# A change to a kernel

A Trainium2 kernel in Tile. Each change is traced through the code before it is run; then its result is given, and at the end why.

## The inputs

From the reference program:

~~~python
D_MODEL = 1024
BATCH = 1
SEQ = 1024
DEPTH = 1
MEM_LEN = 256
RET_HEADS = 4
RET_HEAD_DIM = 128
RET_WIDTH = RET_HEADS * RET_HEAD_DIM
DIFF_HEADS = 4
DIFF_HALF_DIM = 64
DIFF_V_DIM = 2 * DIFF_HALF_DIM
DIFF_WIDTH = DIFF_HEADS * DIFF_V_DIM
MIX_WIDTH = RET_WIDTH + DIFF_WIDTH
IN_COLS = 4 * RET_WIDTH + 3 * DIFF_WIDTH
MEM_HEADS = 4
MEM_HEAD_DIM = D_MODEL // MEM_HEADS
D_FF = 2816
CHUNK = 128
Q_BLOCK = 128
EPS = 1e-6
NEG_BIG = -1e30
kernel_name = "hybrid_retention_diffattn_macaron"
_drawn_inputs = setup_inputs
def setup_inputs(seed: int = 0) -> dict:
    key = jax.random.key(seed)
    ks = iter(jax.random.split(key, 40))
    def dense(fan_in, fan_out):
        return jax.random.normal(next(ks), (DEPTH, fan_in, fan_out), jnp.float32) * fan_in ** -0.5
    def gain(n):
        return 1.0 + 0.02 * jax.random.normal(next(ks), (DEPTH, n), jnp.float32)
    def small(n):
        return 0.1 * jax.random.normal(next(ks), (DEPTH, n), jnp.float32)
    return {
        "x": jax.random.normal(next(ks), (BATCH, SEQ, D_MODEL), jnp.float32),
        "mem": jax.random.normal(next(ks), (BATCH, MEM_LEN, D_MODEL), jnp.float32),
        "norm_ffn1": gain(D_MODEL),
        "ffn1_w1": dense(D_MODEL, D_FF),
        "ffn1_w3": dense(D_MODEL, D_FF),
        "ffn1_w2": dense(D_FF, D_MODEL),
        "norm_mix": gain(D_MODEL),
        "w_in": dense(D_MODEL, IN_COLS),
        "ret_norm": gain(RET_HEAD_DIM),
        "diff_q_norm": gain(DIFF_HALF_DIM),
        "diff_k_norm": gain(DIFF_HALF_DIM),
        "lambda_q1": small(DIFF_HALF_DIM),
        "lambda_k1": small(DIFF_HALF_DIM),
        "lambda_q2": small(DIFF_HALF_DIM),
        "lambda_k2": small(DIFF_HALF_DIM),
        "diff_norm": gain(DIFF_V_DIM),
        "w_out": dense(MIX_WIDTH, D_MODEL),
        "norm_mem_q": gain(D_MODEL),
        "norm_mem_kv": gain(D_MODEL),
        "mem_w_q": dense(D_MODEL, D_MODEL),
        "mem_w_kv": dense(D_MODEL, 2 * D_MODEL),
        "mem_q_norm": gain(MEM_HEAD_DIM),
        "mem_k_norm": gain(MEM_HEAD_DIM),
        "mem_w_o": dense(D_MODEL, D_MODEL),
        "norm_ffn2": gain(D_MODEL),
        "ffn2_w1": dense(D_MODEL, D_FF),
        "ffn2_w3": dense(D_MODEL, D_FF),
        "ffn2_w2": dense(D_FF, D_MODEL),
        "norm_out": gain(D_MODEL),
    }
def setup_inputs(seed=0):
    import zlib
    import numpy as np
    out = dict(_drawn_inputs(seed))
    spreads = {}
    factors = {'norm_ffn1': 5.005,
     'ret_norm': 7.787,
     'diff_q_norm': 5.885,
     'diff_k_norm': 5.821,
     'lambda_k2': 3.257,
     'diff_norm': 6.088,
     'norm_mem_q': 8.0,
     'norm_mem_kv': 8.0,
     'mem_q_norm': 8.0,
     'mem_k_norm': 8.0,
     'norm_ffn2': 8.0,
     'norm_out': 2.736}
    for name, (base, spread) in spreads.items():
        noise = np.random.default_rng([zlib.crc32(name.encode()), seed]).standard_normal(out[name].shape)
        drawn = base * np.exp(spread * noise) if base else spread * noise
        out[name] = __import__('jax').numpy.asarray(drawn.astype(out[name].dtype))
    for name, factor in factors.items():
        out[name] = (out[name] * factor).astype(out[name].dtype)
    return out
~~~

## The kernel

This version passes the check below. Parts that the changes do not touch are left out, as marked.

~~~python
from contextlib import ExitStack
from itertools import chain
import math
import numpy as np
import concourse.bass as bass
import concourse.tile as tile
from concourse import bacc, mybir
from concourse.bass_utils import run_bass_kernel_spmd
from concourse.masks import make_identity
F32 = mybir.dt.float32
F32R = mybir.dt.float32r
# ... lines 12 to 17 stand in the diff
H = 512
NK = 8
M = 256
NF = 22
CF = 2
EPS = 1e-6
LAM_INIT = 0.2
G_FFN1, G_MIX, G_MEMQ, G_MEMKV, G_FFN2, G_OUT = 0, 8, 16, 24, 32, 40
G_RET, G_DQ0, G_DQ1, G_DK, G_DN, G_MQ, G_MK = 48, 49, 50, 51, 52, 53, 55
G_N = 57
U_W13, U_W2A = 0, 44
U_FFN = 66
U_IN = 66
U_OUT = U_IN + 28
U_KV = U_OUT + 8
U_Q = U_KV + 16
U_O = U_Q + 8
U_F2 = U_O + 8
U_N = U_F2 + U_FFN
class Layer:
    def __init__(self, ctx, tc, x, mem, wts, gains, lam, ret_c, alibi, out):
        self.tc, self.nc = tc, tc.nc
        self.x_in, self.mem_in, self.wts, self.alibi, self.out = x, mem, wts, alibi, out
        self.const = ctx.enter_context(tc.tile_pool(name="const", bufs=1))
        self.wr = ctx.enter_context(tc.tile_pool(name="wr", bufs=3))
        self.wp = ctx.enter_context(tc.tile_pool(name="wp", bufs=12))
        self.ap = ctx.enter_context(tc.tile_pool(name="ap", bufs=32))
        self.tp = ctx.enter_context(tc.tile_pool(name="tp", bufs=6))
        self.sp = ctx.enter_context(tc.tile_pool(name="sp", bufs=4))
        self.dp = ctx.enter_context(tc.tile_pool(name="dp", bufs=1, space=bass.MemoryType.DRAM))
        self.pm = ctx.enter_context(tc.tile_pool(name="pm", bufs=4, space=bass.MemoryType.PSUM))
# ... lines 49 to 65 stand in the diff
        return self.pl.tile(list(shape), F32, name="big", tag="big")
    def consts(self, gains, lam, ret_c):
        nc, c = self.nc, self.const
# ... lines 69 to 77 stand in the diff
        make_identity(nc, self.ident)
        self.bd = c.tile([P, P], F32, name="bd")
        nc.vector.memset(self.bd, 0.0)
        nc.vector.memset(self.bd[0:64, 0:64], 1.0)
        nc.vector.memset(self.bd[64:128, 64:128], 1.0)
        self.lnb = c.tile([P, 1], F32, name="lnb")
        nc.vector.memset(self.lnb, -20.0 * math.log(2.0))
        pr = self.t([P, 2, 64])
        nc.vector.tensor_tensor(pr, lt[:, 0:4:2], lt[:, 1:4:2], op=ALU.mult)
# ... lines 87 to 103 stand in the diff
    def split(self, full, hi, lo):
        self.nc.scalar.copy(hi, full)
        self.flip ^= 1
        eng = self.nc.vector if self.flip else self.nc.gpsimd
        eng.tensor_tensor(lo, full, hi.bitcast(F32), op=ALU.subtract)
    def mm3(self, ps, w, x, start, stop):
        mm = self.nc.tensor.matmul
        mm(ps, w[0], x[0], start=start, stop=False)
        mm(ps, w[0], x[1], start=False, stop=False)
        mm(ps, w[1], x[0], start=False, stop=stop)
    def rstd(self, ps, n, out):
# ... lines 115 to 139 stand in the diff
        acc = None
        for x in xs:
            sq = self.a(x.shape)
            nc.scalar.activation(sq, x, AF.Square)
            if acc is None:
                acc = sq
# ... lines 146 to 165 stand in the diff
        xn = []
        for h in range(2):
            xn.append(self.scaled(self.x[h], gain))
            acc = self.squares(self.x[h])
            self.late[h] = (acc, r[:, h], None if rt is None else rt[:, 4 * h:4 * h + 4])
        return xn, r
    def due(self, h):
        if self.late[h] is not None:
# ... lines 174 to 238 stand in the diff
            for j in range(2):
                w = self.weight(U_KV + 2 * hd + j)
                ps = self.mm_ps([P, M])
                self.proj(ps, w, mn)
                if acc is not None:
                    self.stats(acc, r0, rt)
# ... lines 245 to 271 stand in the diff
            vd = self.dp.tile([P, 2, H], F32, name=f"vd{n}")
            nc.gpsimd.dma_start(out=vd, in_=vt)
            self.vd.append(vd)
    def feat(self, u, xn, evac):
        w = self.weight(u)
        for h in range(2):
            ps = self.mm_ps()
            self.proj(ps, w, xn[h])
            self.due(h)
            evac(h, ps)
            yield
    def tok(self, u, xn, evac):
        w = [self.weight(u), self.weight(u + 1)]
        for tb in range(0, 8, 2):
            ps = self.mm_ps([P, 2, 2, P])
# ... lines 287 to 293 stand in the diff
            evac(tb, ps)
            yield
    def ret_v(self, pair, xn, rt, v):
        nc = self.nc
        v += [self.a([P, 4, 2, P]) for _ in range(2)]
        def evac(tb, ps):
            m = self.sp.tile([P, 2, 2, 1], F32, name="mu", tag="mu")
            dst = v[tb // 4][:, tb % 4:tb % 4 + 2]
            for i in range(2):
                nc.scalar.activation(dst[:, i], ps[:, i], AF.Copy, scale=rt[:, tb + i:tb + i + 1])
            nc.vector.reduce_sum(m, dst, axis=AX.X)
            nc.vector.scalar_tensor_tensor(dst, m.broadcast_to([P, 2, 2, P]), -1.0 / P, dst, op0=ALU.mult, op1=ALU.add)
        yield from self.tok(U_IN + 12 + 2 * pair, xn, evac)
    def diff_v(self, pair, xn, rt, v):
        v += [self.a([P, 4, 2, P]) for _ in range(2)]
        def evac(tb, ps):
# ... lines 310 to 361 stand in the diff
        nc.scalar.copy(st[:, 0, ch[1]], kvp[:, 0, ch[0]])
        for c in range(1, 7):
            n = c + 1
            nc.vector.scalar_tensor_tensor(st[:, n // 4, ch[n]], st[:, c // 4, ch[c]], cd, kvp[:, c // 4, ch[c]],
                                           op0=ALU.mult, op1=ALU.add)
        yield
        o = self.a([P, 2, H])
        for h in range(2):
            op = self.mm_ps()
            for c in range(4 * h, 4 * h + 4):
                nc.tensor.matmul(op[:, ch[c]], v[c // 4][:, c % 4, par], sm[:, h, ch[c]], start=True, stop=c == 0)
# ... lines 373 to 381 stand in the diff
        yield
        ps = self.big_ps()
# ... lines 384 to 410 stand in the diff
        W = (ib + 1) * P
        t0 = (7 - ib) * P
        mn, sums, rr = self.s(2), self.s(2), self.s(2)
        pr = []
        for m in range(2):
            ps = self.big_ps([P, T])
            for c in range(0, W, H):
                e = min(W, c + H)
                nc.tensor.matmul(ps[:, c:e], qqk[m][:, ib // 4, ib % 4 * P:ib % 4 * P + P], k[:, c:e],
                                 start=True, stop=True)
# ... lines 421 to 428 stand in the diff
        nc.gpsimd.tensor_scalar(pr[0][:, :W], pr[0][:, :W], rr[:, 0:1], 0.0, op0=ALU.mult, op1=ALU.add)
# ... lines 430 to 446 stand in the diff
            for c in range(0, W, H):
                e = min(W, c + H)
                ps = self.mm_ps()
# ... lines 450 to 455 stand in the diff
                nc.tensor.matmul(op[:, ib % 4 * P:ib % 4 * P + P], v[jb // 4][:, jb % 4, par], at[:, jb * P:jb * P + P],
                                 start=jb == 0, stop=jb == ib)
# ... lines 458 to 484 stand in the diff
        xd = self.spill_x("m")
# ... lines 486 to 507 stand in the diff
            for kp in range(4):
                d = self.dp.tile([P, 2, H], F32, name=f"x{tag}{h}{kp}")
                self.nc.gpsimd.dma_start(out=d, in_=self.x[h][kp])
                xd.append(d)
        return xd
    def load_x(self, xd):
        for h in range(2):
            for kp in range(4):
# ... lines 516 to 518 left out
    def out_proj(self, u, os):
        ws = [self.weight(u + j) for j in range(4)]
        for h in range(2):
            for kp in range(4):
                ps = self.big_ps()
                for d in range(2):
                    for j in range(4):
                        o = os[j]
                        self.mm3(ps[:, d], self.w_of(ws[j], 2 * kp + d), (o[0][:, h], o[1][:, h]), j == 0, j == 3)
                x = self.x[h][kp]
                self.nc.vector.tensor_tensor(x, ps, x, op=ALU.add)
                yield
    def cross(self):
        xn, r = self.norm_x(G_MEMQ)
# ... lines 533 to 544 stand in the diff
        sq = [self.a([P, 2, H]) for _ in range(2)]
        for j in range(2):
            def evac(h, ps):
# ... lines 548 to 561 stand in the diff
        for i in range(2):
            t0 = (2 * tp + i) % 4 * P
            for j in range(2):
                nc.tensor.matmul(ps[:, i], q[j][:, tp // 2, t0:t0 + P], kt[:, j], start=j == 0, stop=j == 1)
        mx, sums = self.s(2), self.s(2)
        nc.vector.reduce_max(mx, ps, axis=AX.X)
# ... lines 568 to 591 stand in the diff
                ptp = self.big_ps()
            for i in range(2):
                t0 = (2 * tp + i) % 4 * P
                for m in range(2):
                    nc.tensor.transpose(ptp[:, m, t0:t0 + P], p[:, i, m * P:m * P + P], self.ident)
            if tp % 2:
                for m in range(2):
# ... lines 599 to 637 stand in the diff
def _tokens(w, cols):
    k, n = w.shape
    kb = 1024 // cols
    return (w.reshape(k // P // kb, kb, P, n // cols, cols).transpose(3, 0, 2, 1, 4)
            .reshape(n // cols * (k // P // kb), P, 1024))
def _rows(w):
    return w.reshape(w.shape[0] // P, P, w.shape[1])
def _shape_constants():
# ... lines 646 to 652 left out
    alibi = np.zeros((4, P, T), np.float32)
# ... lines 654 to 656 left out
        alibi[h] = np.where(dist >= 0, -slope * dist * 8, np.float32(-8e30))
    return ret, alibi
def kernel(**inputs):
# ... lines 660 to 662 left out
    def ffn(n):
        w13 = np.stack([_columns(w[f"{n}_w1"]), _columns(w[f"{n}_w3"])], 1).reshape(2 * NF, P, D)
        return [w13, _rows(w[f"{n}_w2"])]
# ... lines 666 to 671 left out
    wts = np.ascontiguousarray(np.concatenate(units, 0))
# ... lines 673 to 675 left out
    dq, dk = inp["diff_q_norm"][0], inp["diff_k_norm"][0]
# ... lines 677 to 680 left out
    lam = np.stack([inp[n][0] for n in ("lambda_q1", "lambda_k1", "lambda_q2", "lambda_k2")])
    ret_c, alibi = _shape_constants()
# ... lines 683 to 694 left out
~~~

## The check

Each version is built for the chip and then run in the instruction-level simulator with its race detector on. The run must end, and the outputs must be finite and agree with the reference within bounds. A version can fail by a data race, a semaphore race, a deadlock, NaN or inf, wrong values, a read of memory that it has not written, or a refusal by the build. The simulator fills memory that was never written with NaN and refuses most reads of bytes that still belong to an earlier tile. Tile gives a tile its slot at its first write; tiles of one tag take their slots in the order in which the code first writes them, while other ready work may be reordered; a deadlock over slots is found when the kernel is built.

## Change 1, to the kernel above

~~~diff
--- before.py
+++ after.py
@@ -12,6 +12,8 @@
 AF = mybir.ActivationFunctionType
 ALU = mybir.AluOpType
 AX = mybir.AxisListType
+TABLES = {AF.Silu: "silu_and_others", AF.Exp: "natural_log_exp_and_others"}
+ISSUE_ORDER = mybir.DependencyInfo(mybir.DependencyClass.NoSync, mybir.DependencyReason.DATA)
 P = 128
 T = 1024
 D = 1024
@@ -49,17 +51,16 @@
         self.pl = ctx.enter_context(tc.tile_pool(name="pl", bufs=2, space=bass.MemoryType.PSUM))
         self.flip = 0
         self.late = [None, None]
+        self.table, self.table_load, self.table_users = None, None, []
         self.consts(gains, lam, ret_c)
     def a(self, shape, dtype=F32):
-        return self.ap.tile(shape, dtype, name="a", tag="a")
+        return self.ap.tile(list(shape), dtype, name="a", tag="a")
     def w(self, shape, dtype=F32):
-        return self.wp.tile(shape, dtype, name="w", tag="w")
+        return self.wp.tile(list(shape), dtype, name="w", tag="w")
     def t(self, shape=(P, H), dtype=F32):
         return self.tp.tile(list(shape), dtype, name="t", tag="t")
     def s(self, n):
         return self.sp.tile([P, n], F32, name=f"s{n}", tag=f"s{n}")
-    def s8(self, shape):
-        return self.sp.tile(list(shape), F32, name="s8", tag="s8")
     def mm_ps(self, shape=(P, H)):
         return self.pm.tile(list(shape), F32, name="mm", tag="mm")
     def big_ps(self, shape=(P, 2, H)):
@@ -69,9 +70,9 @@
         self.g = c.tile([P, G_N], F32, name="gains")
         nc.scalar.dma_start(out=self.g, in_=gains)
         self.retc = c.tile([P, 9, P], F32, name="retc")
-        nc.scalar.dma_start(out=self.retc, in_=ret_c)
+        nc.gpsimd.dma_start(out=self.retc, in_=ret_c)
         lt = self.t([P, 4, 64])
-        nc.scalar.dma_start(out=lt, in_=lam)
+        nc.gpsimd.dma_start(out=lt, in_=lam)
         self.ones = c.tile([P, P], F32, name="ones")
         nc.vector.memset(self.ones, 1.0)
         self.ident = c.tile([P, P], F32, name="ident")
@@ -87,17 +88,29 @@
         ls = c.tile([P, 2], F32, name="lam_s")
         nc.vector.reduce_sum(ls, pr, axis=AX.X)
         le = c.tile([P, 2], F32, name="lam_e")
-        nc.scalar.activation(le, ls, AF.Exp)
+        self.act(le, ls, AF.Exp)
         self.sgn = c.tile([P, 2], F32, name="sgn")
         nc.vector.memset(self.sgn[:, 0:1], 1.0)
         nc.vector.scalar_tensor_tensor(self.sgn[:, 1:2], le[:, 1:2], -LAM_INIT, le[:, 0:1],
                                        op0=ALU.add, op1=ALU.subtract)
         nc.vector.tensor_scalar(self.g[:, G_DN:G_DN + 1], self.g[:, G_DN:G_DN + 1],
                                 1.0 - LAM_INIT, 0.0, op0=ALU.mult, op1=ALU.add)
+    def after(self, ins, others):
+        for o in others:
+            self.tc.add_manual_dep(ins.ins, o.ins.name, ISSUE_ORDER, reason="activation tables")
+    def act(self, out, in_, func, **kw):
+        kind = AF.Silu if func == AF.Silu else AF.Exp
+        users = self.table_users
+        if kind != self.table:
+            load = self.nc.scalar.preload_act_table_set(TABLES[kind])
+            self.after(load, users)
+            self.table, self.table_load, self.table_users = kind, load, []
+        ins = self.nc.scalar.activation(out, in_, func, **kw)
+        self.after(ins, [self.table_load])
+        self.table_users.append(ins)
     def weight(self, u):
-        nc = self.nc
         raw = self.wr.tile([P, 1024], F32, name="raw", tag="raw")
-        nc.sync.dma_start(out=raw, in_=self.wts[u])
+        self.nc.sync.dma_start(out=raw, in_=self.wts[u])
         hi, lo = self.w([P, 1024], F32R), self.w([P, 1024], F32R)
         self.split(raw, hi, lo)
         return hi, lo
@@ -115,25 +128,26 @@
         nc = self.nc
         w = list(ps.shape)
         size = int(np.prod(w[1:]))
-        mk = self.a if size > H else self.t if size > 8 else self.s8
-        v, l = mk(w), mk(w)
+        v, l = (self.s(size)[:, :] if size <= 8 else self.t(w) if size <= H else self.a(w) for _ in range(2))
         nc.vector.tensor_scalar(v, ps, 1.0 / n, EPS, op0=ALU.mult, op1=ALU.add)
-        nc.scalar.activation(l, v, AF.Ln, scale=2.0 ** -40)
-        nc.scalar.activation(out, l, AF.Exp, scale=-0.5, bias=self.lnb)
+        self.act(l, v, AF.Ln, scale=2.0 ** -40)
+        self.act(out, l, AF.Exp, scale=-0.5, bias=self.lnb)
         nc.scalar.activation(l, out, AF.Square)
         nc.vector.scalar_tensor_tensor(v, l, -0.5, v, op0=ALU.mult, op1=ALU.mult)
         nc.vector.scalar_tensor_tensor(out, v, 1.5, out, op0=ALU.add, op1=ALU.mult)
+    def gain(self, i):
+        return self.g[:, i:i + 1]
     def scaled(self, xs, gain):
         nc = self.nc
         got = []
-        for kp, x in enumerate(xs):
+        for x in xs:
             hi, lo = self.a(x.shape, F32R), self.a(x.shape, F32R)
-            for j in range(2):
-                gcol = self.g[:, gain + 2 * kp + j:gain + 2 * kp + j + 1]
-                nc.scalar.activation(hi[:, j], x[:, j], AF.Copy, scale=gcol)
-                nc.vector.scalar_tensor_tensor(lo[:, j], x[:, j], gcol, hi[:, j].bitcast(F32),
+            for j in range(x.shape[1]):
+                g = self.gain(gain + len(got))
+                nc.scalar.activation(hi[:, j], x[:, j], AF.Copy, scale=g)
+                nc.vector.scalar_tensor_tensor(lo[:, j], x[:, j], g, hi[:, j].bitcast(F32),
                                                op0=ALU.mult, op1=ALU.subtract)
-            got.append((hi, lo))
+                got.append((hi[:, j], lo[:, j]))
         return got
     def squares(self, xs):
         nc = self.nc
@@ -146,20 +160,21 @@
             else:
                 nc.vector.tensor_tensor(acc, acc, sq, op=ALU.add)
         return acc
+    def sums(self, ps, acc):
+        n = acc.shape[1]
+        for j in range(n):
+            self.nc.tensor.matmul(ps, self.ones, acc[:, j], start=j == 0, stop=j == n - 1)
     def stats(self, acc, r, rt=None):
-        nc = self.nc
-        width = acc.shape[2]
+        _, n, width = acc.shape
         ps = self.mm_ps([P, width])
-        for j in range(2):
-            nc.tensor.matmul(ps, self.ones, acc[:, j], start=j == 0, stop=j == 1)
+        self.sums(ps, acc)
         self.rstd(ps, D, r)
         if rt is not None:
-            n = width // P
-            ps = self.mm_ps([P, n])
-            for t in range(n):
-                for j in range(2):
-                    nc.tensor.matmul(ps[:, t:t + 1], acc[:, j, t * P:t * P + P], self.ones[:, 0:1],
-                                     start=j == 0, stop=j == 1)
+            ps = self.mm_ps([P, width // P])
+            for t in range(width // P):
+                for j in range(n):
+                    self.nc.tensor.matmul(ps[:, t:t + 1], acc[:, j, t * P:t * P + P], self.ones[:, 0:1],
+                                          start=j == 0, stop=j == n - 1)
             self.rstd(ps, D, rt)
     def norm_x(self, gain, rt=None):
         r = self.a([P, 2, H])
@@ -174,65 +189,73 @@
             self.stats(*self.late[h])
             self.late[h] = None
     @staticmethod
-    def k_of(xn, k):
-        return xn[k // 2][0][:, k % 2], xn[k // 2][1][:, k % 2]
-    @staticmethod
     def w_of(w, k, n=P):
         return w[0][:, k * n:(k + 1) * n], w[1][:, k * n:(k + 1) * n]
     def proj(self, ps, w, xn):
         for k in range(NK):
-            self.mm3(ps, self.w_of(w, k), self.k_of(xn, k), k == 0, k == NK - 1)
+            self.mm3(ps, self.w_of(w, k), xn[k], k == 0, k == NK - 1)
     def ffn(self, base, gain):
         nc = self.nc
         xn, r = self.norm_x(gain)
         prev = None
-        for c in range(NF // CF + 1):
-            gs = [None, None]
-            if c < NF // CF:
+        for c in range(NF // CF):
+            gs = [[self.a([P, CF, H], F32R) for _ in range(2)] for _ in range(2)]
+            for j in range(CF):
+                f = c * CF + j
+                w1, w3 = self.weight(base + U_W13 + 2 * f), self.weight(base + U_W13 + 2 * f + 1)
                 for h in range(2):
-                    gs[h] = (self.a([P, CF, H], F32R), self.a([P, CF, H], F32R))
-                for j in range(CF):
-                    f = c * CF + j
-                    w1, w3 = self.weight(base + U_W13 + 2 * f), self.weight(base + U_W13 + 2 * f + 1)
-                    for h in range(2):
-                        pa, pb = self.mm_ps(), self.mm_ps()
-                        self.proj(pa, w1, xn[h])
-                        self.proj(pb, w3, xn[h])
-                        self.due(h)
-                        u, g = self.t(), self.t()
-                        nc.vector.tensor_tensor(u, pa, r[:, h], op=ALU.mult)
-                        nc.scalar.activation(u, u, AF.Silu)
-                        nc.vector.tensor_tensor(g, pb, r[:, h], op=ALU.mult)
-                        nc.gpsimd.tensor_tensor(g, g, u, op=ALU.mult)
-                        self.split(g, gs[h][0][:, j], gs[h][1][:, j])
-                    if j == 0 and prev is not None:
-                        self.down(base, c - 1, prev)
-                prev = gs
-            else:
-                self.down(base, c - 1, prev)
-    def down(self, base, c, gs):
+                    pa, pb = self.mm_ps(), self.mm_ps()
+                    self.proj(pa, w1, xn[h])
+                    self.proj(pb, w3, xn[h])
+                    self.due(h)
+                    u, g = self.t(), self.t()
+                    nc.vector.tensor_tensor(u, pa, r[:, h], op=ALU.mult)
+                    self.act(u, u, AF.Silu)
+                    nc.vector.tensor_tensor(g, pb, r[:, h], op=ALU.mult)
+                    nc.gpsimd.tensor_tensor(g, g, u, op=ALU.mult)
+                    self.split(g, gs[h][0][:, j], gs[h][1][:, j])
+                if j == 0 and prev is not None:
+                    for _ in self.down(base, c - 1, prev):
+                        pass
+            prev = gs
+        return base, NF // CF - 1, prev
+    def down(self, base, c, gs, pieces=((0, 0, H), (1, 0, H))):
         w2 = [self.weight(base + U_W2A + c * CF + j) for j in range(CF)]
-        for h in range(2):
+        for h, t0, t1 in pieces:
             for kp in range(4):
-                ps = self.big_ps()
+                ps = self.big_ps()[:, :, :t1 - t0]
                 for d in range(2):
                     for j in range(CF):
-                        g = (gs[h][0][:, j], gs[h][1][:, j])
+                        g = [v[:, j, t0:t1] for v in gs[h]]
                         self.mm3(ps[:, d], self.w_of(w2[j], 2 * kp + d), g, j == 0, j == CF - 1)
-                x = self.x[h][kp]
+                x = self.x[h][kp][:, :, t0:t1]
                 self.nc.vector.scalar_tensor_tensor(x, ps, 0.5, x, op0=ALU.mult, op1=ALU.add)
-    def mem_kv(self):
-        nc = self.nc
+            yield h, t0, t1
+    def load_mem(self):
         mem = []
-        for kp in range(4):
-            m = self.a([P, 2, M])
-            nc.sync.dma_start(out=m, in_=self.mem_in[2 * kp * P:(2 * kp + 2) * P, :].rearrange("(j p) t -> p j t", p=P))
+        for q in range(2):
+            m = self.a([P, 4, M])
+            self.nc.scalar.dma_start(out=m, in_=self.mem_in[4 * q * P:4 * (q + 1) * P, :].rearrange("(j p) t -> p j t", p=P))
             mem.append(m)
+        return mem
+    def mem_kv(self, mem):
+        nc = self.nc
         mn = self.scaled(mem, G_MEMKV)
         r0 = self.t([P, M])
         rt = self.sp.tile([P, 2], F32, name="mrt", tag="mrt")
         acc = self.squares(mem)
         self.kd, self.vd = [], []
+        heads = []
+        def finish(kt, sq):
+            ps = self.mm_ps([P, M])
+            self.sums(ps, sq)
+            r = self.t([P, M])
+            self.rstd(ps, M, r)
+            for j in range(2):
+                nc.vector.scalar_tensor_tensor(kt[:, j], kt[:, j], self.gain(G_MK + j), r, op0=ALU.mult, op1=ALU.mult)
+            kd = self.dp.tile([P, 2, M], F32, name=f"kd{len(self.kd)}")
+            nc.gpsimd.dma_start(out=kd, in_=kt)
+            self.kd.append(kd)
         for hd in range(4):
             kt = self.a([P, 2, M])
             sq = self.t([P, 2, M])
@@ -245,27 +268,20 @@
                     acc = None
                 nc.vector.tensor_tensor(kt[:, j], ps, r0, op=ALU.mult)
                 nc.scalar.activation(sq[:, j], kt[:, j], AF.Square)
-            ps = self.mm_ps([P, M])
-            for j in range(2):
-                nc.tensor.matmul(ps, self.ones, sq[:, j], start=j == 0, stop=j == 1)
-            r = self.t([P, M])
-            self.rstd(ps, M, r)
-            for j in range(2):
-                nc.vector.scalar_tensor_tensor(kt[:, j], kt[:, j], self.g[:, G_MK + j:G_MK + j + 1], r,
-                                               op0=ALU.mult, op1=ALU.mult)
-            kd = self.dp.tile([P, 2, M], F32, name=f"kd{hd}")
-            nc.gpsimd.dma_start(out=kd, in_=kt)
-            self.kd.append(kd)
+            heads.append((kt, sq))
+            if hd:
+                finish(*heads[hd - 1])
         for n in range(2):
             ps = [self.mm_ps(), self.mm_ps()]
             for kp in range(4):
                 w = self.weight(U_KV + 8 + 4 * n + kp)
                 for j in range(2):
                     k = 2 * kp + j
-                    wk = self.w_of(w, j, H)
                     for mt in range(2):
-                        xk = [v[:, mt * P:(mt + 1) * P] for v in self.k_of(mn, k)]
-                        self.mm3(ps[mt], xk, wk, k == 0, k == NK - 1)
+                        xk = [v[:, mt * P:(mt + 1) * P] for v in mn[k]]
+                        self.mm3(ps[mt], xk, self.w_of(w, j, H), k == 0, k == NK - 1)
+                if n == 0 and kp == 0:
+                    finish(*heads[3])
             vt = self.a([P, 2, H])
             for mt in range(2):
                 nc.scalar.activation(vt[:, mt], ps[mt], AF.Copy, scale=rt[:, mt:mt + 1])
@@ -287,7 +303,7 @@
             for i in range(2):
                 t0 = (tb + i) % 4 * P
                 for k in range(NK):
-                    xk = [v[:, t0:t0 + P] for v in self.k_of(xn[tb // 4], k)]
+                    xk = [v[:, t0:t0 + P] for v in xn[tb // 4][k]]
                     self.mm3(ps[:, i].rearrange("p a b -> p (a b)"), xk,
                              self.w_of(w[k // 4], k % 4, 256), k == 0, k == NK - 1)
             self.due(tb // 4)
@@ -310,52 +326,43 @@
             for i in range(2):
                 self.nc.scalar.activation(v[tb // 4][:, tb % 4 + i], ps[:, i], AF.Copy, scale=rt[:, tb + i:tb + i + 1])
         yield from self.tok(U_IN + 24 + 2 * pair, xn, evac)
-    def store_o(self, i, o):
-        od = self.dp.tile([P, 2, H], F32, name=f"od{i}")
-        self.nc.gpsimd.dma_start(out=od, in_=o)
-        self.od[i] = od
     def ret_proj(self, hd, xn, r, qks):
         nc = self.nc
         q, k, sg = (self.a([P, 2, H]) for _ in range(3))
         qks += [q, k, sg]
         def decay(dst, c):
             rc = self.a([P, 2, H])
-            self.due(0)
-            self.due(1)
             nc.gpsimd.tensor_tensor(rc.rearrange("p h (c i) -> p (h c) i", i=P),
                                     r.rearrange("p h (c i) -> p (h c) i", i=P),
                                     c.unsqueeze(1).broadcast_to([P, 8, P]), op=ALU.mult)
             return lambda h, ps: nc.vector.tensor_tensor(dst[:, h], ps, rc[:, h], op=ALU.mult)
-        def gate(h, ps):
-            nc.vector.tensor_tensor(sg[:, h], ps, r[:, h], op=ALU.mult)
-            nc.scalar.activation(sg[:, h], sg[:, h], AF.Silu)
         yield from self.feat(U_IN + hd, xn, decay(q, self.retc[:, hd]))
         yield from self.feat(U_IN + 4 + hd, xn, decay(k, self.retc[:, 4 + hd]))
-        yield from self.feat(U_IN + 8 + hd, xn, gate)
-    def ret_attn(self, hd, qks, v):
+        yield from self.feat(U_IN + 8 + hd, xn,
+                             lambda h, ps: nc.vector.tensor_tensor(sg[:, h], ps, r[:, h], op=ALU.mult))
+    def ret_attn(self, hd, qks, v, done):
         nc = self.nc
         q, k, sg = qks
         cd = float(np.exp(np.float32(np.log1p(-2.0 ** (-5.0 - hd))) * np.float32(P)))
         par = hd % 2
-        mask = self.retc[:, 8]
         ch = [slice(c % 4 * P, c % 4 * P + P) for c in range(8)]
         kt = self.a([P, 2, H])
-        kv_sb = self.a([P, 2, H])
-        sm = self.a([P, 2, H])
-        st = self.a([P, 2, H])
         for h in range(2):
             ps = self.mm_ps()
             for c in range(4 * h, 4 * h + 4):
                 nc.tensor.transpose(ps[:, ch[c]], k[:, h, ch[c]], self.ident)
             nc.scalar.activation(kt[:, h], ps, AF.Copy, scale=cd)
         yield
+        sm = self.a([P, 2, H])
         scp = self.big_ps()
         for c in range(8):
             nc.tensor.matmul(scp[:, c // 4, ch[c]], k[:, c // 4, ch[c]], q[:, c // 4, ch[c]], start=True, stop=True)
         nc.vector.tensor_tensor(sm.rearrange("p h (c i) -> p (h c) i", i=P),
                                 scp.rearrange("p h (c i) -> p (h c) i", i=P),
-                                mask.unsqueeze(1).broadcast_to([P, 8, P]), op=ALU.mult)
+                                self.retc[:, 8].unsqueeze(1).broadcast_to([P, 8, P]), op=ALU.mult)
+        self.act(sg, sg, AF.Silu)
         yield
+        st = self.a([P, 2, H])
         kvp = self.big_ps()
         for c in range(7):
             nc.tensor.matmul(kvp[:, c // 4, ch[c]], kt[:, c // 4, ch[c]], v[c // 4][:, c % 4, par], start=True, stop=True)
@@ -373,9 +380,9 @@
                 if c:
                     nc.tensor.matmul(op[:, ch[c]], st[:, h, ch[c]], q[:, h, ch[c]], start=False, stop=True)
             nc.vector.tensor_copy(o[:, h], op)
-        yield
-        yield from self.head_norm(o, G_RET, hd, sg)
-    def head_norm(self, o, gain, i, gate=None):
+            yield
+        yield from self.head_norm(o, G_RET, lambda: done(hd, o), sg)
+    def head_norm(self, o, gain, done, gate=None):
         nc = self.nc
         sq, r = (self.a([P, 2, H]) for _ in range(2))
         nc.scalar.activation(sq, o, AF.Square)
@@ -384,27 +391,30 @@
         for h in range(2):
             nc.tensor.matmul(ps[:, h], self.ones, sq[:, h], start=True, stop=True)
         self.rstd(ps, P, r)
-        nc.vector.scalar_tensor_tensor(o, o, self.g[:, gain:gain + 1], r, op0=ALU.mult, op1=ALU.mult)
+        nc.vector.scalar_tensor_tensor(o, o, self.gain(gain), r, op0=ALU.mult, op1=ALU.mult)
         if gate is not None:
-            nc.vector.tensor_tensor(o, o, gate, op=ALU.mult)
-        self.store_o(i, o)
+            nc.gpsimd.tensor_tensor(o, o, gate, op=ALU.mult)
+        done()
         yield
     def diff_proj(self, hd, xn, r, qqk):
         nc = self.nc
         q0, q1, k = (self.a([P, 2, H]) for _ in range(3))
         qqk += [q0, q1, k]
-        for u, dst, outs in ((U_IN + 16 + hd, q0, ((q1, G_DQ1), (q0, G_DQ0))), (U_IN + 20 + hd, k, ((k, G_DK),))):
+        for u, dst, outs in ((U_IN + 20 + hd, k, ((k, G_DK),)), (U_IN + 16 + hd, q0, ((q1, G_DQ1), (q0, G_DQ0)))):
             sq = self.a([P, 2, H])
             def evac(h, ps):
                 nc.vector.tensor_tensor(dst[:, h], ps, r[:, h], op=ALU.mult)
                 nc.scalar.activation(sq[:, h], dst[:, h], AF.Square)
             yield from self.feat(u, xn, evac)
-            ps = self.big_ps()
-            for h in range(2):
-                nc.tensor.matmul(ps[:, h], self.bd, sq[:, h], start=True, stop=True)
-            self.rstd(ps, 64, sq)
-            for o, g in outs:
-                nc.vector.scalar_tensor_tensor(o, dst, self.g[:, g:g + 1], sq, op0=ALU.mult, op1=ALU.mult)
+            self.later.append(lambda dst=dst, outs=outs, sq=sq: self.qk_norm(dst, outs, sq))
+        yield
+    def qk_norm(self, dst, outs, sq):
+        ps = self.big_ps()
+        for h in range(2):
+            self.nc.tensor.matmul(ps[:, h], self.bd, sq[:, h], start=True, stop=True)
+        self.rstd(ps, 64, sq)
+        for o, g in outs:
+            self.nc.vector.scalar_tensor_tensor(o, dst, self.gain(g), sq, op0=ALU.mult, op1=ALU.mult)
     def diff_soft(self, qqk, bias, ib):
         nc = self.nc
         k = qqk[2].rearrange("p h t -> p (h t)")
@@ -421,8 +431,7 @@
             p = self.w([P, T])
             nc.vector.tensor_tensor_reduce(out=p[:, :W], in0=ps[:, :W], in1=bias[:, t0:t0 + W], scale=-0.125,
                                            scalar=3.0e38, op0=ALU.add, op1=ALU.min, accum_out=mn[:, m:m + 1])
-            nc.scalar.activation(p[:, :W], p[:, :W], AF.Exp, scale=-1.0, bias=mn[:, m:m + 1],
-                                 accum_out=sums[:, m:m + 1])
+            self.act(p[:, :W], p[:, :W], AF.Exp, scale=-1.0, bias=mn[:, m:m + 1], accum_out=sums[:, m:m + 1])
             pr.append(p)
         nc.vector.reciprocal(rr, sums)
         nc.vector.tensor_tensor(rr, rr, self.sgn, op=ALU.mult)
@@ -430,17 +439,20 @@
         nc.vector.scalar_tensor_tensor(pr[0][:, :W], pr[1][:, :W], rr[:, 1:2], pr[0][:, :W],
                                        op0=ALU.mult, op1=ALU.add)
         return pr[0]
-    def diff_attn(self, hd, qqk, v):
+    def diff_attn(self, hd, qqk, v, nxt, done):
         nc = self.nc
         par = hd % 2
-        bias = self.a([P, T])
-        nc.gpsimd.dma_start(out=bias, in_=self.alibi[hd])
         o = self.a([P, 2, H])
-        p = self.diff_soft(qqk, bias, 0)
-        yield
         op = None
+        if hd == 0:
+            self.first = self.diff_first(hd, qqk)
+            yield
+        bias, p = self.first
         for ib in range(8):
-            pn = self.diff_soft(qqk, bias, ib + 1) if ib < 7 else None
+            if ib < 7:
+                pn = self.diff_soft(qqk, bias, ib + 1)
+            elif nxt is not None:
+                self.first = self.diff_first(hd + 1, nxt)
             yield
             W = (ib + 1) * P
             at = self.w([P, T])
@@ -450,6 +462,7 @@
                 for j in range(c, e, P):
                     nc.tensor.transpose(ps[:, j - c:j - c + P], p[:, j:j + P], self.ident)
                 nc.scalar.copy(at[:, c:e], ps[:, :e - c])
+            yield
             if ib % 4 == 0:
                 op = self.mm_ps()
             for jb in range(ib + 1):
@@ -458,27 +471,46 @@
             if ib % 4 == 3:
                 nc.vector.tensor_copy(o[:, ib // 4], op)
             p = pn
-            yield
-        yield from self.head_norm(o, G_DN, 4 + hd)
-    @staticmethod
-    def weave(main, fill, every=1):
-        n = 0
-        for _ in main:
-            n += 1
-            if n % every == 0:
+        yield
+        self.later_gen = self.head_norm(o, G_DN, lambda: done(4 + hd, o))
+    def diff_first(self, hd, qqk):
+        bias = self.a([P, T])
+        self.nc.gpsimd.dma_start(out=bias, in_=self.alibi[hd])
+        return bias, self.diff_soft(qqk, bias, 0)
+    def weave(self, main, fill, steps):
+        main, fill = list(main), list(fill)
+        fill = chain(*fill)
+        due = 0.0
+        n_fill = steps[1]
+        for _ in chain(*main):
+            due += n_fill / steps[0]
+            while due >= 1.0:
+                due -= 1.0
                 next(fill, None)
+                if self.later:
+                    self.later.pop(0)()
+            if self.later_gen is not None and next(self.later_gen, self) is self:
+                self.later_gen = None
         for _ in fill:
-            pass
+            if self.later:
+                self.later.pop(0)()
+        while self.later:
+            self.later.pop(0)()
+    def store_o(self, i, o):
+        od = self.dp.tile([P, 2, H], F32, name=f"od{i}")
+        self.nc.gpsimd.dma_start(out=od, in_=o)
+        self.od[i] = od
     def load_o(self, rows):
-        nc = self.nc
         os = []
         for i in rows:
             o = self.a([P, 2, H])
-            nc.sync.dma_start(out=o, in_=self.od[i])
-            hi, lo = self.a([P, 2, H], F32R), self.a([P, 2, H], F32R)
-            self.split(o, hi, lo)
-            os.append((hi, lo))
+            self.nc.gpsimd.dma_start(out=o, in_=self.od[i])
+            os.append(self.split_o(o))
         return os
+    def split_o(self, o):
+        hi, lo = self.a(o.shape, F32R), self.a(o.shape, F32R)
+        self.split(o, hi, lo)
+        return hi, lo
     def mixer(self):
         rt = self.sp.tile([P, 8], F32, name="rt", tag="rt")
         xn, r = self.norm_x(G_MIX, rt)
@@ -486,22 +518,27 @@
         self.od = {}
         rv, dv = [[], []], [[], []]
         dq, rq = [[] for _ in range(4)], [[] for _ in range(4)]
-        self.weave(self.diff_v(0, xn, rt, dv[0]), iter(()))
-        self.weave(self.diff_proj(0, xn, r, dq[0]), iter(()))
-        self.weave(self.diff_attn(0, dq[0], dv[0]),
-                   chain(self.diff_proj(1, xn, r, dq[1]), self.diff_v(1, xn, rt, dv[1])), 2)
-        self.weave(self.diff_attn(1, dq[1], dv[0]),
-                   chain(self.diff_proj(2, xn, r, dq[2]), self.ret_v(0, xn, rt, rv[0])), 2)
-        self.weave(self.diff_attn(2, dq[2], dv[1]),
-                   chain(self.diff_proj(3, xn, r, dq[3]), self.ret_proj(0, xn, r, rq[0])), 2)
-        self.weave(self.diff_attn(3, dq[3], dv[1]),
-                   chain(self.ret_proj(1, xn, r, rq[1]), self.ret_v(1, xn, rt, rv[1])), 2)
-        self.weave(self.ret_attn(0, rq[0], rv[0]), self.ret_proj(2, xn, r, rq[2]))
-        self.weave(self.ret_attn(1, rq[1], rv[0]), self.ret_proj(3, xn, r, rq[3]))
+        self.weave([self.diff_proj(0, xn, r, dq[0]), self.diff_v(0, xn, rt, dv[0])], [iter(range(9))], (9, 9))
+        fills = [
+            [self.diff_proj(1, xn, r, dq[1]), self.diff_v(1, xn, rt, dv[1])],
+            [self.diff_proj(2, xn, r, dq[2]), self.ret_v(0, xn, rt, rv[0])],
+            [self.diff_proj(3, xn, r, dq[3]), self.ret_proj(0, xn, r, rq[0])],
+            [self.ret_proj(1, xn, r, rq[1]), self.ret_v(1, xn, rt, rv[1])],
+        ]
+        for hd, n in zip(range(4), (9, 9, 11, 10)):
+            self.weave([self.diff_attn(hd, dq[hd], dv[hd // 2], dq[hd + 1] if hd < 3 else None, self.store_o)],
+                       fills[hd], (17, n))
+        self.weave([self.ret_attn(0, rq[0], rv[0], self.store_o)], [self.ret_proj(2, xn, r, rq[2])], (7, 6))
+        self.weave([self.ret_attn(1, rq[1], rv[0], self.store_o)], [self.ret_proj(3, xn, r, rq[3])], (7, 6))
+        os = [None] * 4
+        def keep(i, o):
+            os[i] = self.split_o(o)
+        da = self.load_o(range(4, 8))
+        os[:2] = self.load_o(range(2))
         self.load_x(xd)
-        os = self.load_o(range(4, 8))
-        self.weave(chain(self.ret_attn(2, rq[2], rv[1]), self.ret_attn(3, rq[3], rv[1])), self.out_proj(U_OUT + 4, os))
-        self.weave(self.out_proj(U_OUT, self.load_o(range(4))), iter(()))
+        last = self.ret_attn(2, rq[2], rv[1], keep), self.ret_attn(3, rq[3], rv[1], keep)
+        self.weave([(None for _ in zip(*last))], [self.out_proj(U_OUT + 4, da)], (7, 7))
+        self.weave([self.out_proj(U_OUT, os)], [], (1, 0))
     def spill_x(self, tag):
         xd = []
         for h in range(2):
@@ -533,12 +570,13 @@
         xd = self.spill_x("c")
         q = [[] for _ in range(4)]
         os = [[] for _ in range(4)]
-        self.weave(self.cross_q(0, xn, r, q[0]), iter(()))
-        for hd in range(3):
-            self.weave(self.cross_head(hd, q[hd], os[hd]), self.cross_q(hd + 1, xn, r, q[hd + 1]), 2)
+        self.weave([self.cross_q(0, xn, r, q[0]), self.cross_q(1, xn, r, q[1])], [iter(range(9))], (9, 9))
+        for hd in range(2):
+            self.weave([self.cross_head(hd, q, os[hd])], [self.cross_q(hd + 2, xn, r, q[hd + 2])], (10, 5))
         self.load_x(xd)
-        self.weave(self.cross_head(3, q[3], os[3]), self.out_proj(U_O, os[0] + os[1]))
-        self.weave(self.out_proj(U_O + 4, os[2] + os[3]), iter(()))
+        self.weave([self.cross_head(2, q, os[2]), self.cross_head(3, q, os[3])],
+                   [self.out_proj(U_O, os[0] + os[1])], (18, 8))
+        self.weave([self.out_proj(U_O + 4, os[2] + os[3])], [], (1, 0))
     def cross_q(self, hd, xn, r, q):
         nc = self.nc
         q += [self.a([P, 2, H]) for _ in range(2)]
@@ -548,14 +586,15 @@
                 nc.vector.tensor_tensor(q[j][:, h], ps, r[:, h], op=ALU.mult)
                 nc.scalar.activation(sq[j][:, h], q[j][:, h], AF.Square)
             yield from self.feat(U_Q + 2 * hd + j, xn, evac)
-        ps = self.big_ps()
-        for h in range(2):
+        def norm():
+            ps = self.big_ps()
+            for h in range(2):
+                for j in range(2):
+                    nc.tensor.matmul(ps[:, h], self.ones, sq[j][:, h], start=j == 0, stop=j == 1)
+            self.rstd(ps, M, sq[0])
             for j in range(2):
-                nc.tensor.matmul(ps[:, h], self.ones, sq[j][:, h], start=j == 0, stop=j == 1)
-        self.rstd(ps, M, sq[0])
-        for j in range(2):
-            nc.vector.scalar_tensor_tensor(q[j], q[j], self.g[:, G_MQ + j:G_MQ + j + 1], sq[0],
-                                           op0=ALU.mult, op1=ALU.mult)
+                nc.vector.scalar_tensor_tensor(q[j], q[j], self.gain(G_MQ + j), sq[0], op0=ALU.mult, op1=ALU.mult)
+        self.later.append(norm)
     def cross_soft(self, q, kt, tp):
         nc = self.nc
         ps = self.mm_ps([P, 2, M])
@@ -568,24 +607,30 @@
         nc.vector.tensor_scalar(mx, mx, -0.0625, 0.0, op0=ALU.mult, op1=ALU.add)
         p = self.t([P, 2, M])
         for i in range(2):
-            nc.scalar.activation(p[:, i], ps[:, i], AF.Exp, scale=0.0625, bias=mx[:, i:i + 1],
-                                 accum_out=sums[:, i:i + 1])
+            self.act(p[:, i], ps[:, i], AF.Exp, scale=0.0625, bias=mx[:, i:i + 1], accum_out=sums[:, i:i + 1])
         nc.vector.reciprocal(sums, sums)
         nc.vector.tensor_tensor(p, p, sums.unsqueeze(2).broadcast_to([P, 2, M]), op=ALU.mult)
         return p
-    def cross_head(self, hd, q, os):
-        nc = self.nc
-        kt = self.t([P, 2, M])
-        nc.gpsimd.dma_start(out=kt, in_=self.kd[hd])
-        vt = self.t([P, 2, M])
-        nc.gpsimd.dma_start(out=vt, in_=self.vd[hd // 2][:, :, hd % 2 * M:hd % 2 * M + M])
+    def cross_first(self, hd, q):
+        kt, vt = self.w([P, 2, M]), self.w([P, 2, M])
+        self.nc.gpsimd.dma_start(out=kt, in_=self.kd[hd])
+        self.nc.gpsimd.dma_start(out=vt, in_=self.vd[hd // 2][:, :, hd % 2 * M:hd % 2 * M + M])
+        return kt, vt, self.cross_soft(q, kt, 0)
+    def cross_head(self, hd, qs, os):
+        nc = self.nc
+        q = qs[hd]
         pt = [self.a([P, 2, H]) for _ in range(2)]
         os += [(self.a([P, 2, H], F32R), self.a([P, 2, H], F32R)) for _ in range(2)]
-        p = self.cross_soft(q, kt, 0)
-        yield
+        if hd == 0:
+            self.first = self.cross_first(0, q)
+            yield
+        kt, vt, p = self.first
         ptp = None
         for tp in range(4):
-            pn = self.cross_soft(q, kt, tp + 1) if tp < 3 else None
+            if tp < 3:
+                pn = self.cross_soft(q, kt, tp + 1)
+            elif hd < 3:
+                self.first = self.cross_first(hd + 1, qs[hd + 1])
             yield
             h = tp // 2
             if tp % 2 == 0:
@@ -599,39 +644,45 @@
                     nc.scalar.copy(pt[m][:, h], ptp[:, m])
             p = pn
             yield
-        for h in range(2):
-            for e in range(2):
-                hi, lo = os[e]
-                ps = self.mm_ps()
-                for m in range(2):
-                    nc.tensor.matmul(ps, vt[:, m, e * P:e * P + P], pt[m][:, h], start=m == 0, stop=m == 1)
-                nc.scalar.copy(hi[:, h], ps)
-                nc.vector.tensor_tensor(lo[:, h], ps, hi[:, h].bitcast(F32), op=ALU.subtract)
-            yield
+            if tp % 2:
+                for e in range(2):
+                    hi, lo = os[e]
+                    ps = self.mm_ps()
+                    for m in range(2):
+                        nc.tensor.matmul(ps, vt[:, m, e * P:e * P + P], pt[m][:, h], start=m == 0, stop=m == 1)
+                    nc.scalar.copy(hi[:, h], ps)
+                    nc.vector.tensor_tensor(lo[:, h], ps, hi[:, h].bitcast(F32), op=ALU.subtract)
     def run(self):
         nc = self.nc
-        self.mem_kv()
+        self.later, self.later_gen = [], None
+        mem = self.load_mem()
         self.x = [[], []]
         for h in range(2):
             for kp in range(4):
                 x = self.a([P, 2, H])
-                nc.scalar.dma_start(out=x, in_=self.x_in[2 * kp * P:(2 * kp + 2) * P, h * H:(h + 1) * H]
+                nc.gpsimd.dma_start(out=x, in_=self.x_in[2 * kp * P:(2 * kp + 2) * P, h * H:(h + 1) * H]
                                     .rearrange("(j p) t -> p j t", p=P))
                 self.x[h].append(x)
-        self.ffn(0, G_FFN1)
+        self.mem_kv(mem)
+        for _ in self.down(*self.ffn(0, G_FFN1)):
+            pass
         self.mixer()
         self.cross()
-        self.ffn(U_F2, G_FFN2)
-        for h in range(2):
-            r = self.t()
-            self.stats(self.squares(self.x[h]), r)
-            for kp in range(4):
-                y = self.a([P, 2, H])
-                for j in range(2):
-                    gcol = self.g[:, G_OUT + 2 * kp + j:G_OUT + 2 * kp + j + 1]
-                    nc.vector.scalar_tensor_tensor(y[:, j], self.x[h][kp][:, j], gcol, r, op0=ALU.mult, op1=ALU.mult)
-                nc.sync.dma_start(out=self.out[2 * kp * P:(2 * kp + 2) * P, h * H:(h + 1) * H]
-                                  .rearrange("(j p) t -> p j t", p=P), in_=y)
+        for h, t0, t1 in self.down(*self.ffn(U_F2, G_FFN2), ((0, 0, H), (1, 0, M), (1, M, H))):
+            self.finish(h, t0, t1)
+    def finish(self, h, t0, t1):
+        nc = self.nc
+        xs = [x[:, :, t0:t1] for x in self.x[h]]
+        r = self.t([P, t1 - t0])
+        self.stats(self.squares(xs), r)
+        for kp in range(4):
+            y = self.a([P, 2, t1 - t0])
+            for j in range(2):
+                eng = nc.vector
+                eng.scalar_tensor_tensor(y[:, j], xs[kp][:, j], self.gain(G_OUT + 2 * kp + j), r,
+                                         op0=ALU.mult, op1=ALU.mult)
+            nc.sync.dma_start(out=self.out[2 * kp * P:(2 * kp + 2) * P, h * H + t0:h * H + t1]
+                              .rearrange("(j p) t -> p j t", p=P), in_=y)
 def _columns(w):
     k, n = w.shape
     return w.reshape(k // P, P, n // P, P).transpose(2, 1, 0, 3).reshape(n // P, P, k)
~~~

### Trace

1. The diff in order.
 - Constants, `act`, `after`: activation-table preloads and issue-order edges on ScalarE.
 - `s8` goes; `rstd` picks `s(size)`, `t` or `a`. The constant DMAs move to gpsimd.
 - `scaled` returns one pair per k index; `k_of` goes. `sums` and `stats` use the shape of `acc`.
 - `ffn` and `down`: the last `down` is handed to the caller in pieces. Memory is loaded in two [P,4,M] tiles; `finish` lags one head.
 - `ret_proj`: the gate's Silu moves to `ret_attn`. `diff_proj`: k first, norms put in `self.later`.
 - `diff_attn`: the next head's `diff_first` runs at ib=7; `head_norm` becomes `self.later_gen`, run in the next weave.
 - `weave`: fractional interleave. `mixer`, `cross`: new schedules; kt and vt move to tag "w".
 - `run`, `finish`: tail by pieces, x loads on gpsimd.
 No pool's `bufs` changes: tag "a" 32, "w" 12, "mm" 4, "big" 2.

2. Table loads. Could edges form a cycle? `after(load, users)` points a load at earlier users, and each `act` points at the current load. All edges go backwards in code order. Copy and Square take no edge; the Trainium skill says on its ScalarE page that cheap functions such as copy sit in every set as filler. Closed as far as the printed lines show.

3. `scaled` indices. With [P,2,H] tiles, `gain + len(got)` runs 0..7 over 4 tiles; with [P,4,M] over 2 tiles it is again 0..7. `proj` reads `xn[k]` for k=0..7. `self.gain(G_DQ1)` and the rest keep their columns. Closed.

4. `ffn` slots. x 8, xn 16, r 1, `prev` 4, `gs` 4 make 33 against 32. The 33rd is `gs[1][1]`, first written before `down(prev)` in code. `down` needs no "a" tile: its matmuls read `prev` and its update writes x in place, so it can go ahead of the blocked write and free `prev`. A count over 32 is thus harmless when later work that frees a slot needs no later tile of the tag, directly or through another full pool.

5. Cross. In the hd=1 weave, before the first `os[1]` writes: xn 16, r 1, os[0] 4, q[1] 2, q[2] 2, q[3][0] 1, its sq 1, pt 2 = 29; four more make 33. `cross_soft(…, 3)` comes later but its matmuls need only "mm" and free q[1]. Closed the same way. For "w": `out_proj` holds 8, kt and vt of two heads hold 4, in all 12. Norms in `later` are popped before their readers: `cross_first(3)` follows the hd=1 weave, whose last `while self.later` runs q[3]'s norm.

6. Mixer, deferred `head_norm`. Head hd's generator ends by setting `self.later_gen`, so the norm runs in the next weave. Its tiles: sq, then in `rstd` on a 1024-wide ps `v` and `l` from `self.a`, then `r`. sq frees after the ones matmuls, so v, l and r coexist, with `o` still live.
 Weave hd=1: xn 16, r 1, dv0 2, dv1 2, dq1 3, bias 1, o0 1 = 26. The step-2 fill adds k and sq, 28; with v, l, r that is 31. It fits. Weave hd=2 also starts at 26: dv1 2, dq2 3, bias 1, rv0 2, o1 1 on top of 17. It fits.

7. Weave hd=3. Live: xn 16 (still read by `ret_proj` 1 to 3 and `ret_v` 1), r 1, dv1 2, dq3 3, bias3 1 (from `diff_first` at head 2's ib=7), rv0 2, rq0 3, o2 1 = 29.
 Step 1: `soft(1)`, then yield. due = 10/17 = 0.588, no fill. `later_gen` writes sq: 30.
 Step 2: due 1.176, fill 1: `decay` writes rc (31), evac writes rq1's q (32). Then `later_gen` goes on: v takes sq's slot (32), l needs a 33rd, r a 34th.
 Does something free two slots without a later "a" tile?

8. First slot: rc. Fill 2 at step 4 (due 1.353) is the h=1 half of q: matmuls in "mm", evac reads rc and writes the already placed q. It needs no new "a" tile, so rc frees and l is placed. Live again: 28 (the 29 without o2), o2, q, v, l = 32. r still lacks a slot.

9. Second slot. v and l wait for r: `act(out, l, AF.Exp …)` writes r, and their last reads follow it. o2 waits for r. rv0 and rq0 are read only by `ret_attn(0)` in the next weave. xn is read by fills up to `ret_proj(3)`. dv1 is read to ib=7. Only dq3 and bias3 remain, free after `soft(7)`, issued at the start of ib=6 (before step 13). Can main get there while every "a" first write after r is held?

10. "mm" over the steps, 4 slots. Fills fall at steps 2, 4, 6, 7, 9 (due 1.176, 1.353, 1.529, 1.118, 1.294).
 op for ib 0..3 takes one slot. Its exit is `nc.vector.tensor_copy(o[:, ib // 4], op)`, the first write of o3, later than r: held.
 Fill 3 at step 6: k h=0; its evac reads rc2, a new "a" tile after r: held. Fill 4 at step 7: k h=1, held.
 Fill 5 at step 9, after `soft(5)` and before ib=4's transposes: sg h=0; its evac first-writes sg: held.
 That is op, k h0, k h1, sg h0: all 4 slots. The ib=4 transposes need an "mm" tile after these, so `at` for ib=4 is never written.

11. "w" then. `at` of ib=4 is first written before `soft(6)`'s two `p` tiles, and tiles of one tag are first written in code order. So `soft(6)` cannot place its tiles, nor `soft(7)`; dq3 and bias3 stay live. The cycle: r waits for dq3 or bias3, these wait for `soft(7)`, that waits for `at` of ib=4, that waits for an "mm" slot, and all four wait for "a" writes that follow r.

12. Could the count of 29 be one too high? dv0 is dead after head 1, dq2 and bias2 after head 2's `soft(7)`, and the spilled x tiles are not counted. Each of the 29 has a printed reader later. The yield between sq and the ones matmuls is printed (`yield` before `ps = self.big_ps()`), so fill 1 does precede v.

13. Remaining places. `keep` and `split_o` in the last `ret_attn` weave and the final pieces of `down` come after the stop. The gate's Silu after `sm` follows sg's writes from the fills. The weave at hd=3 is met first: every schedule that keeps tag order runs out of "a" slots at r, and the build would find that cycle before any value is computed. The forecast is a deadlock over slots.

Verdict before the run: it deadlocks (chance of passing: 9 in 100).

### Result

The version deadlocked.

~~~text
DeadlockException: Deadlock detected!
Tile a_7431 (needed by I-7481, InstActivation from kernel.py::108) is waiting for a slot of tag 'a' (without tag= or offset=, a tile's tag is its name) of pool 'ap' (bufs=32); all of that tag's slots are held by a_5003, a_5004, a_5005, a_5010, a_5011, a_5016, a_5017, a_5022, a_5023, a_5039, a_5040, a_5045, a_5046, a_5051, a_5052, a_5057, a_5058, a_5843, a_5844, a_6494, a_6495, a_6809, a_6834, a_6835, a_6836, a_7110, a_7111, a_7112, a_7313, a_7437, a_7477, a_7478.
Tile raw_8211 (needed by I-8212, InstDMACopy from kernel.py::113) is waiting for a slot of tag 'raw' (without tag= or offset=, a tile's tag is its name) of pool 'wr' (bufs=3); all of that tag's slots are held by raw_7782, raw_7788, raw_8110.
Tile mm_7709 (needed by I-7710, InstMatmult from kernel.py::463) is waiting for a slot of tag 'mm' (without tag= or offset=, a tile's tag is its name) of pool 'pm' (bufs=4); all of that tag's slots are held by mm_7488, mm_7571, mm_7619, mm_7682.
Tile big_7857 (needed by I-7858, InstMatmult from kernel.py::429) is waiting for a slot of tag 'big' (without tag= or offset=, a tile's tag is its name) of pool 'pl' (bufs=2); all of that tag's slots are held by big_7727, big_7733.
If the tiles on a line above must be live at the same time, raise bufs= for their tag or give some of them another tag.
  line 742, in kernel: with tile.TileContext(nc) as tc, ExitStack() as ctx:
~~~

## Trying a fix

Steps 7 to 11 found this. `a_7431`, needed at line 108, is their `r`; `a_7477` and `a_7478` are the held `v` and `l`, and `mm_7709` is the ib=4 transpose. The norm must need one "a" tile fewer, with the schedule kept.

~~~diff
--- before.py
+++ after.py
@@ -129,10 +129,10 @@
         w = list(ps.shape)
         size = int(np.prod(w[1:]))
-        v, l = (self.s(size)[:, :] if size <= 8 else self.t(w) if size <= H else self.a(w) for _ in range(2))
+        v = self.s(size)[:, :] if size <= 8 else self.t(w) if size <= H else self.a(w)
         nc.vector.tensor_scalar(v, ps, 1.0 / n, EPS, op0=ALU.mult, op1=ALU.add)
-        self.act(l, v, AF.Ln, scale=2.0 ** -40)
-        self.act(out, l, AF.Exp, scale=-0.5, bias=self.lnb)
-        nc.scalar.activation(l, out, AF.Square)
-        nc.vector.scalar_tensor_tensor(v, l, -0.5, v, op0=ALU.mult, op1=ALU.mult)
+        self.act(out, v, AF.Ln, scale=2.0 ** -40)
+        self.act(out, out, AF.Exp, scale=-0.5, bias=self.lnb)
+        nc.vector.scalar_tensor_tensor(v, v, -0.5, out, op0=ALU.mult, op1=ALU.mult)
+        nc.vector.tensor_tensor(v, v, out, op=ALU.mult)
         nc.vector.scalar_tensor_tensor(out, v, 1.5, out, op0=ALU.add, op1=ALU.mult)
     def gain(self, i):
~~~

Without `l`, `v` takes the slot of `sq` and `r` takes the slot of `rc` once fill 2 has read it: 32 of 32. The Newton step keeps its formula and differs in rounding only. Later, `rv1[0]` is a 33rd tile, but `soft(7)` needs no "a" tile and frees `dq3`; the ret_attn weaves and cross also reach 32 or clear the same way. The risk is a value fault or miscount behind this stop. Chance of passing: 82 in 100.

The patched version passed the check.

The patch cures the fault for the check, as the build now ends and the values pass; it was not run on a chip. The deferred norm stays. `Square` on ScalarE is given up, and VectorE has one more instruction. "must need one "a" tile fewer" is too strong. By count, a small change of the order fits as well: finishing `later_gen` before step 2's fill puts v, l and r at 32; that was not run.

## Why change 1 failed

The rule is the check's: tiles of one tag are first written in code order, so a write that waits for a slot holds back every later first write of its tag. The wait is harmless only if some holder frees without one of those writes, directly or through another full pool. In the kernel before the change, `yield from self.head_norm` ran at the end of `diff_attn`, when bias and q/k were dead.

On a chip. The build stops while the instructions are being ordered, so no program exists and nothing reaches a chip.

The trace in hindsight. The forecast of the trace was right, by the right cause. Steps 7, 8, 10 and 11 decided it and hold; step 8's list equals the 32 holders of the message. Step 9 reaches the right conclusion but has one slip: `rv[0]` is read by `ret_attn(0)` and also by `ret_attn(1)`. Both come after this weave, so its two tiles stay live all the same. Step 6 is borne out: the first norm to block is head 2's, which runs in head 3's weave.

Step 1's "The constant DMAs move to gpsimd" is too broad: the `ret_c` and `lam` loads move, but the gains load stays on `nc.scalar`, which has no bearing on the deadlock. Step 2 took Square as filler; the Trainium skill's sentence on cheap functions names relu, copy, identity and abs, so that was partly a guess.

The closings in step 5 were not reached by the failing build. The patched version got through those places, though with one temporary fewer in `rstd`. No second fault showed.

To carry over. When work that writes tiles, such as a head's normalisation, is moved to where other tiles are live, count the live tiles of its tag at its worst step, temporaries included. Then ask whether any holder can free without a later first write in that tag or in a pool which that write stalls.
